# A change to a kernel

A Trainium2 kernel in raw Bass. Each change is traced through the code before it is run; then its result is given, and at the end why.

## The inputs

From the reference program:

~~~python
D_MODEL = 1024
BATCH = 1
SEQ = 512
DEPTH = 2
GRID_W = 64
Q_BLOCK = 128
ROPE_THETA = 10000.0
EPS = 1e-6
GQA_HEADS = 8
GQA_KV_HEADS = 2
GQA_GROUP = GQA_HEADS // GQA_KV_HEADS
GQA_HEAD_DIM = 64
GQA_WIDTH = GQA_HEADS * GQA_HEAD_DIM
GQA_KV_WIDTH = GQA_KV_HEADS * GQA_HEAD_DIM
MLA_HEADS = 8
MLA_Q_RANK = 256
MLA_KV_RANK = 128
MLA_NOPE_DIM = 64
MLA_ROPE_DIM = 32
MLA_V_DIM = 64
MLA_QK_DIM = MLA_NOPE_DIM + MLA_ROPE_DIM
MLA_WIDTH = MLA_HEADS * MLA_V_DIM
MIX_WIDTH = GQA_WIDTH + MLA_WIDTH
IN_SIZES = (GQA_WIDTH, GQA_KV_WIDTH, GQA_KV_WIDTH, MLA_Q_RANK, MLA_KV_RANK + MLA_ROPE_DIM)
IN_WIDTH = sum(IN_SIZES)
IN_OFFSETS = tuple(int(v) for v in np.cumsum(IN_SIZES)[:-1])
MEM_TOKENS = 256
MEM_HEADS = 4
MEM_HEAD_DIM = 128
MEM_WIDTH = MEM_HEADS * MEM_HEAD_DIM
N_EXPERTS = 16
EXPERT_FF = 512
EC_CAPACITY_FACTOR = 2
CTX_LEN = 256
N_GROUPS = 4
GROUP_W = D_MODEL // N_GROUPS
HEAD_DIM = 64
N_HEADS = GROUP_W // HEAD_DIM
NA_WIN_ROWS = 8
NA_WIN_COLS = 16
def setup_inputs(seed=0):
    out = dict(first_inputs(seed))
    for name, value in second_inputs(seed + 1).items():
        if name != "x":
            out[name + "_2"] = value
    return out
def setup_inputs(seed=0):
    import zlib
    import numpy as np
    out = dict(_drawn_inputs(seed))
    spreads = {}
    factors = {'gqa_q_norm': 3.982,
     'gqa_k_norm': 3.686,
     'mla_q_norm': 3.524,
     'out_norm_gqa': 2.927,
     'out_norm_mla': 3.155,
     'ln_mem': 8.0,
     'ln_mem_kv': 8.0,
     'ln_ffn': 3.695,
     'ln_final': 2.809,
     'norm1_g_2': 7.996,
     'norm2_g_2': 4.569,
     'na_rpb_2': 41.251,
     'sgu_ln_g_2': 8.0,
     'sgu_ln_b_2': 8.0,
     'sgu_b_2': 8.0,
     'diff_lq1_2': 8.0,
     'diff_lk1_2': 8.0,
     'diff_lq2_2': 8.0,
     'diff_lk2_2': 8.0,
     'diff_subln_g_2': 64.0,
     'final_g_2': 9.061}
    for name, (base, spread) in spreads.items():
        noise = np.random.default_rng([zlib.crc32(name.encode()), seed]).standard_normal(out[name].shape)
        drawn = base * np.exp(spread * noise) if base else spread * noise
        out[name] = __import__('jax').numpy.asarray(drawn.astype(out[name].dtype))
    for name, factor in factors.items():
        out[name] = (out[name] * factor).astype(out[name].dtype)
    return out
~~~

## The kernel

This version passes the check below. Parts that the changes do not touch are left out, as marked.

~~~python
import math
from contextlib import ExitStack
import numpy as np
import concourse.bass as bass
from concourse import mybir
from concourse.alu_op_type import AluOpType as ALU
F32 = mybir.dt.float32
F32R = mybir.dt.float32r
ACT = mybir.ActivationFunctionType
AX = mybir.AxisListType.X
ADD, MUL, SUB, MAX = ALU.add, ALU.mult, ALU.subtract, ALU.max
P = 128
D = 1024
KD = D // P
T = 512
TB = T // P
# ... lines 17 to 19 left out
HQ = 8
NOPE, ROPE = 64, 32
QK = NOPE + ROPE
EXPERTS, CAP, FF = 16, 64, 512
# ... lines 24 to 26 left out
GRID = 64
ROWS = T // GRID
# ... lines 29 to 34 left out
WINDOW = (0, 8, 24, 32)
WIDE = 32 * ROWS
# ... lines 37 to 63 left out
def constants():
# ... lines 65 to 83 left out
    def angles(dim, base=10000.0):
        axis = dim // 2
        inv = (f(base) ** (-np.arange(0, axis, 2, dtype=f) / f(axis))).astype(f)
        return np.concatenate([row[:, None] * inv, col[:, None] * inv], 1).astype(f)
    ag, am = angles(64), angles(32)
    tabs = np.zeros((P, 6, T), f)
    tabs[:, 0] = np.cos(ag).T[np.arange(P) % 32]
# ... lines 91 to 98 stand in the diff
    tabs[:, 5] = np.sin(am).T[pick]
    def dft(n):
        a = 2.0 * np.pi * ((np.arange(n)[:, None] * np.arange(n)[None, :]) % n) / n
        return np.cos(a), np.sin(a)
    def rows(a):
# ... lines 104 to 114 left out
    qc, kc = np.arange(GRID)[:, None], np.arange(GRID)[None, :]
# ... lines 116 to 119 left out
    slots = np.tile(np.arange(CAP, dtype=f), (P, 1))
    misc = np.concatenate([mask, slots], 1)
    return {"k_mats": mats, "k_tabs": tabs.reshape(P, -1), "k_fourier": fourier, "k_misc": np.ascontiguousarray(misc)}
def spans(n, width):
    return [(c, min(c + width, n)) for c in range(0, n, width)]
HEAD_ORDER = [h for j in range(4) for h in (j, 4 + j)]
# ... lines 126 to 132 stand in the diff
    "w_kv_b": [((0, 128), (0, 1024))],
    "w_q_b": [((0, 256), (0, 1024))],
    "w_o": [(ROWS_ALL, c) for c in spans(1024, 256)],
# ... lines 136 to 156 left out
    lead, (rows, cols) = a.shape[:-2], a.shape[-2:]
# ... lines 158 to 167 left out
        self.known, self.sems, self.at = known, sems, {}
    def put(self, key, value):
        assert key not in self.at, key
        self.at[key] = value
    def after(self, key):
        sem, value = self.known[key] if self.known is not None else ("tensor_step", 1)
        return self.sems[sem], value
class Done:
    def __init__(self, steps, name):
        self.steps, self.name, self.count = steps, name, 0
    def __call__(self, *keys):
        self.count += 1
        for key in keys:
# ... lines 181 to 190 left out
        self.steps, self.name, self.slots, self.n, self.owner, self.former = steps, name, slots, 0, {}, None
    def take(self, key):
        slot = self.n % len(self.slots)
        self.n += 1
        self.former = self.free(self.owner[slot]) if slot in self.owner else None
        self.owner[slot] = key
        self.steps.put(("slot", self.name, key), slot)
        return self.slots[slot]
# ... lines 199 to 206 left out
    def get(self, key):
        known = self.steps.known
        return self.slots[0 if known is None else known[("slot", self.name, key)]]
# ... lines 210 to 212 left out
    def free(self, key):
        return ("free", self.name, key)
def build(nc, A, known):
    ctx = ExitStack()
    with ctx:
        def sem(name):
            return ctx.enter_context(nc.semaphore(name))
# ... lines 220 to 222 left out
        after = st.after
# ... lines 224 to 238 left out
        def sb(name, n, dtype=F32, stack=ctx):
            return stack.enter_context(nc.sbuf_tensor(name, [P, n], dtype))
# ... lines 241 to 252 left out
        def rounded(name, at, n):
            with ExitStack() as place:
                if at:
                    sb(f"below_{name}", at, stack=place)
                return sb(name, n, F32R, stack=place)
# ... lines 258 to 271 left out
        class Carve:
            def __init__(self, at=0):
                self.at = at
            def __call__(self, *dims):
                n = int(np.prod(dims))
                self.at += n
                assert self.at <= ARENA, (self.at, ARENA)
                return self.shaped(arena[:, self.at - n:self.at], dims)
            def shaped(self, a, dims):
                if len(dims) == 2:
                    a = a.rearrange("p (a b) -> p a b", a=dims[0])
                elif len(dims) == 3:
                    a = a.rearrange("p (a b c) -> p a b c", a=dims[0], b=dims[1])
                return a
            def rounded(self, name, *dims):
                at = self.at
                self(*dims)
                return self.shaped(rounded(name, at, self.at - at)[:, :], dims)
            def ring(self, name, n, *dims):
                return Ring(st, name, [self(*dims) for _ in range(n)])
        PB = Ring(st, "PB", banks[0:6])
        PB.pairs = [p[:, :] for p in pairs[0:3]]
        PO = Ring(st, "PO", banks[6:8])
        W = Ring(st, "W", [w[:, :] for w in weights])
# ... lines 296 to 386 left out
        dims_of = {key: dims for key, _, dims in chunks}
        load_order = [key for key, _, _ in chunks]
        WF = lambda key: ("free", "W", key)
# ... lines 390 to 396 stand in the diff
                  dict(feat=1, wave=2, w_u=(0, 3), w_sv=(1, 4), w_out0=(2, 3), w_nq=(0, 4), w_nk=(2, 3), w_s=1, w_nv=(0, 4), w_out2=(1, 3),
                       w_dv=(2, 4), w_dq=(0, 3), w_dk=(1, 4), w_out1=(2, 3), w_out3=(0, 4))]
# ... lines 399 to 423 left out
        for n, key in enumerate(load_order):
# ... lines 425 to 466 left out
        for l in range(L):
            t = f".mix{l}"
            c = Carve()
            b = dict(TAB=c(4, T), H=c(KD, T))
            b["HL"] = Carve(4 * T).rounded(f"mix_low{l}", KD, T)
# ... lines 472 to 482 stand in the diff
            b = dict(V=c(2, 512), KT=c(4, CT), H=c(KD, T), QT=c(4, T), MR=c(KD, CT), MNH=c.rounded(f"mem_high{l}", KD, CT))
            b.update(HL=Carve(4 * T).rounded(f"mem_tokens_low{l}", KD, T), MNL=Carve(16 * T).rounded(f"mem_low{l}", KD, CT))
            c = Carve(26 * T)
            b.update(HH=c.rounded(f"mem_tokens_high{l}", KD, T), O=c(4, T), OH=c.rounded(f"mem_out_high{l}", 4, T),
# ... lines 487 to 517 left out
        for l in range(L):
# ... lines 519 to 542 left out
            b["STAGE"] = nc.dram_tensor(f"na_stage{l}", (T, 256), F32, kind="Internal").ap()
# ... lines 544 to 554 left out
            b["STAGE"] = [nc.dram_tensor(f"df_stage{l}_{j}", (4, P, T + CT), F32, kind="Internal").ap() for j in range(2)]
# ... lines 556 to 568 left out
        def blocks_of(kind, l, pairs, n):
            return [(kind, l, j, q) for j in pairs for q in range(n)]
# ... lines 571 to 578 stand in the diff
            return [u for j in range(2) for u in units("d", l, [j], TB) + (units("dc", l, [j], 2) if l == 0 else [])]
        DF_LAG = 2
        def df_ends(u):
            return u[4] == 1 and u[3] == (TB if u[0] == "d" else 2) - 1
# ... lines 583 to 585 left out
        def df_okey(u):
            return ("o" + u[0], u[1], u[2])
        block = ctx.enter_context(nc.Block())
# ... lines 589 to 597 left out
        def _(eng):
            for i in range(4):
                eng.dma_start(X[:, 2 * i:2 * i + 2, :], A["x"].rearrange("(k p) t -> p k t", p=P)[:, 2 * i:2 * i + 2, :]).then_inc(small["xin", i], 16)
            def stack(l, j):
                S, n = B["df", l], T + CT if l == 0 else T
                to = S["STAGE"][j]
                for i in range(2):
                    eng.wait_ge(*after(("dkh", l, j, i)))
                eng.dma_start(to[0], S["KH"][:, j, :].bitcast(F32)).then_inc(staged_sem[j], 16)
                for i in range(2):
                    eng.wait_ge(*after(("dkl", l, j, i)))
                eng.dma_start(to[1], S["KL"][:, j, :].bitcast(F32)).then_inc(staged_sem[j], 16)
                eng.wait_ge(*after(("dql", l, j)))
                eng.dma_start(to[2, :, 0:n], S["QH"][:, j, 0:n].bitcast(F32)).then_inc(staged_sem[j], 16)
                eng.dma_start(to[3, :, 0:n], S["QL"][:, j, 0:n].bitcast(F32)).then_inc(staged_sem[j], 16)
# ... lines 613 to 616 left out
                for r in range(2):
                    for s in range(2):
                        rows = slice(64 * r + 32 * s, 64 * r + 32 * s + 32)
                        eng.dma_start(S["KS"][j][rows, :, :].bitcast(F32), by_row[s]).then_inc(stacked_sem[j], 16)
                        eng.dma_start(S["QS"][j][rows, :, 0:n].bitcast(F32), by_row[2 + r][:, :, 0:n]).then_inc(stacked_sem[j], 16)
# ... lines 622 to 632 left out
        def _(eng):
            done = Done(st, "tensor_step")
            meet = done.meet
            def weight(key):
                assert key in slot_of and key not in used, key
                used.append(key)
                eng.wait_ge(*after(("w", key)))
                return as_dims(weights[slot_of[key]], dims_of[key])
            def weight_parts(key, ready="split"):
                assert key in slot_of and key not in used, key
                used.append(key)
                eng.wait_ge(*after((ready, key)))
                return [as_dims(a, dims_of[key]) for a in parts_of(key)]
# ... lines 646 to 673 left out
            def tile3(key, lhs, rhs, n=T, free=(), needs=()):
                o = PB.take(key)[:, 0:n]
                if PB.former:
                    eng.wait_ge(*after(PB.former))
                for k, ((ah, al), (bh, bl)) in enumerate(zip(lhs, rhs)):
                    if needs:
                        eng.wait_ge(*after(needs[k]))
                    mm(o, ah, bh, k == 0, False)
                    mm(o, ah, bl, False, False)
                    i = mm(o, al, bh, False, k == len(lhs) - 1)
                i.then_inc(*done(("out", key), *free))
# ... lines 685 to 687 left out
            def tile(key, lhs, rhs, n=T, rows=P, free=(), ring=PB, needs=()):
                o = ring.take(key)[0:rows, 0:n]
                if ring.former:
                    eng.wait_ge(*after(ring.former))
                for k, (a, b) in enumerate(zip(lhs, rhs)):
                    if needs:
                        eng.wait_ge(*after(needs[k]))
                    i = mm(o, a, b, k == 0, k == len(lhs) - 1)
                i.then_inc(*done(("out", key), *free))
# ... lines 697 to 768 left out
            def values(us, S, V, blocks, okey, first, last, q):
# ... lines 770 to 778 left out
                rows = P // n
# ... lines 780 to 788 left out
            def shares(okey, S, nq, heads):
                eng.wait_ge(*after(("rs", okey)))
                o = take_bank(("rb", okey))
                r = S["RS"].get(okey)
                rows = P // heads
                for q in range(nq):
                    for h in range(heads):
                        i = mm(o[rows * h:rows * h + rows, q * P:(q + 1) * P], r[:, q * heads + h:q * heads + h + 1].broadcast_to([P, rows]), mat("ident"))
                i.then_inc(*done(("out", ("rb", okey)), S["RS"].free(okey)))
# ... lines 798 to 815 left out
            for l in range(L):
# ... lines 817 to 826 left out
                wcur = [None]
# ... lines 828 to 852 left out
                def gqa_score(pu):
                    _, _, j, q = pu
# ... lines 855 to 858 left out
                    for n, (a, b) in enumerate(((high, high), (high, low), (low, high))):
                        for h in range(2):
                            r = slice(64 * h, 64 * h + 64)
                            i = mm(o[h], a[r, 1 + j, q * P:q * P + P], b[r, 0, :], n == 0, n == 2)
                            if n == 2:
# ... lines 864 to 884 stand in the diff
                        w = wcur[0] = weight_parts(("w_in", l, 4))
                        tile3(("ckv", l), halves(w, 0), HP)
                    if i == 2:
                        norm_sums(("ckv", l), S, range(1), 1, "one128")
                        tile3(("kr", l), halves(wcur[0], 1), HP, free=(WF(("w_in", l, 4)),))
# ... lines 890 to 901 stand in the diff
                              lambda pu: (gqa_score if pu[0] == "g" else mla_score)(pu),
                              lambda u, c: (S["VG"][:, c, 64 * u[4]:64 * u[4] + 64] if u[0] == "g"
                                            else S["VM"][:, c, 64 * (2 * u[2] + u[4]):64 * (2 * u[2] + u[4]) + 64]),
# ... lines 905 to 919 left out
                for m in range(4):
                    if m % 2 == 0:
                        w = weight_parts(("w_mkv", l, m // 2))
                    tile3(("mk", l, m), halves(w, m % 2), MP, CT,
                          needs=[("mnl", l, k) for k in range(KD)] if m == 0 else (), free=(WF(("w_mkv", l, m // 2)),) if m % 2 else ())
# ... lines 925 to 939 left out
                def mem_score(pu):
                    _, _, j, q = pu
                    eng.wait_ge(*after(("mqc", l, j)))
                    eng.wait_ge(*after(("mkc", l, j)))
                    tile(("S", pu + (0,)), [S["QT"][:, j, q * P:q * P + P]], [S["KT"][:, j, :]], n=CT)
# ... lines 945 to 1119 left out
            for l in range(L):
# ... lines 1121 to 1246 left out
                def na_score(pu):
                    kind, _, j, q = pu
                    at = q * P + (0 if kind == "n" else T)
                    keys = slice(ROWS * WINDOW[q], ROWS * WINDOW[q] + WIDE)
                    products = (("QH", "KH"), ("QH", "KL"), ("QL", "KH"))
                    o = [take_bank(("S", u)) for u in heads_of(pu)]
                    rows = [slice(64 * h, 64 * h + 64) for h in range(2)]
# ... lines 1254 to 1277 left out
                def df_score(u, half):
                    kind, _, j, q, h = u
# ... lines 1280 to 1366 left out
                for n, (kind, s, i) in enumerate(ff_chunks()):
# ... lines 1368 to 1399 left out
                    else:
                        hid = S["HID"].get((l, s))
                        for m in range(4 * i, 4 * i + 4):
                            c = slice(P * (m % 4), P * (m % 4) + P)
                            for part, cols, N, tag in parts:
# ... lines 1405 to 1407 left out
                                tile3(("f2" + part, l, s, m), [(wh[:, k, c], wl[:, k, c]) for k in range(4)],
                                      [(hid[:, k, cols], hid[:, 4 + k, cols]) for k in range(4)], N,
                                      free=((WF(key),) if end else ()) + ((S["HID"].free((l, s)),) if end and i else ()),
                                      needs=[("hid", l, s, k) for k in range(4)] if m == 0 else ())
# ... lines 1412 to 1425 left out
        def _(eng):
# ... lines 1427 to 1451 left out
            def copy(dst, key, src, *keys, ring=PB, **k):
                eng.wait_ge(*after(("out", key)))
                act(dst, src, **k).then_inc(*done(ring.free(key), *keys))
# ... lines 1455 to 1479 left out
            def shares(okey, S, nq):
                b = S["RB"].take(okey)
                if S["RB"].former:
                    eng.wait_ge(*after(S["RB"].former))
                copy(b[:, 0:nq * P], ("rb", okey), PB.get(("rb", okey))[:, 0:nq * P], ("rbc", okey))
# ... lines 1485 to 1494 left out
            def split_high(key):
                eng.wait_ge(*after(("w", key)))
                if high_former[key]:
                    eng.wait_ge(*after(high_former[key]))
                act(parts_of(key)[0], raw_of(key)).then_inc(*done(("high", key)))
            def round_tiles(dst, src, needs, keys):
                for k, (a, b) in enumerate(zip(dst, src)):
                    eng.wait_ge(*after(needs(k)))
                    act(a, b).then_inc(*done(keys(k)))
# ... lines 1504 to 1511 left out
            for l in range(L):
# ... lines 1513 to 1519 left out
                def high(t):
                    eng.wait_ge(*after(("rope", l, t)))
                    act(S["H5R"][:, t, :], S["TA"].get(("g", l, t))).then_inc(*done(("high5", l, t)))
# ... lines 1523 to 1525 left out
                for t in range(5):
# ... lines 1527 to 1530 left out
                    if t in (1, 3):
                        split_high(("w_in", l, 3 + t // 2))
                    if t >= 2:
# ... lines 1534 to 1540 stand in the diff
                    eng.wait_ge(*after(("out", ("cq", l, j))))
                squares(("cq", l), S, [PB.get(("cq", l, j)) for j in range(2)])
                high(4)
                def mla_prep(h):
                    q = S["QM"].take((l, h))
# ... lines 1546 to 1558 stand in the diff
                def out_squares(n, br):
                    squares((br, l), S, [H[:, n * 4 + j, :] for j in range(4)], needs=lambda j: (br + "c", l, j))
                def mix_between(i):
# ... lines 1562 to 1565 left out
                    if i == 2:
                        root(("ckv", l), S)
# ... lines 1568 to 1583 stand in the diff
                out_squares(1, "om")
                M = B["mem", l]
# ... lines 1586 to 1602 left out
                eng.wait_ge(*after(("qmr", l, HQ - 1)))
# ... lines 1604 to 1749 left out
            for l in range(L):
# ... lines 1751 to 1839 left out
                keys = [k for j in range(2) for k in ([(("su", l, j), T)] + ([(("su", l, j, "c"), CT)] if both else []))]
# ... lines 1841 to 2062 left out
        def _(eng):
# ... lines 2064 to 2098 left out
            def apply(tag, S, src, dst, gains, names, n=T, ring=PO, frees=()):
                y = rstd(tag, S, ring, n)
                for k in range(len(src)):
                    keys = names(k) + ((S["Y"].free(tag),) if k == len(src) - 1 else ()) + (tuple(frees[k]) if frees else ())
# ... lines 2103 to 2109 left out
                    eng.tensor_reduce(s[:, 0:1], PB.get(("S", u))[:, 0:n], AX, MAX, negate=True).then_inc(*done(("nb", u)))
# ... lines 2111 to 2120 left out
            def shares(okey, S, us):
                for u in us:
                    eng.wait_ge(*after(("e", u)))
                r = S["RS"].get(okey)[:, 0:4 if okey[0] in ("onc", "odc", "ox") else 8]
                eng.reciprocal(r, r).then_inc(*done(("rs", okey)))
# ... lines 2126 to 2149 left out
            def split_low(key):
                eng.wait_ge(*after(("high", key)))
                high, low = parts_of(key)
                tt(low, raw_of(key), high, SUB).then_inc(*done(("split", key)))
# ... lines 2154 to 2157 left out
            def add_x(stage, m, key):
                eng.wait_ge(*after(("out", key)))
                tt(X[:, m, :], X[:, m, :], PB.get(key), ADD).then_inc(*done(PB.free(key), ("x", stage, m)))
            for l in range(L):
                S = B["mix", l]
                H, tag = S["H"], ("mix", l)
                if l == 0:
                    a = S["AC"].get(tag)
                    for k in range(1, summed_first(tag)):
# ... lines 2167 to 2169 left out
                        tt(a, a, squares_of(tag, S).get((tag, k)), ADD).then_inc(*done(squares_of(tag, S).free((tag, k)), *((("summed", tag),) if k == summed_first(tag) - 1 else ())))
# ... lines 2171 to 2181 left out
                def gqa_norm(t):
                    q = S["QN"].take(("g", l, t))
                    if S["QN"].former:
                        eng.wait_ge(*after(S["QN"].former))
                    apply(("g", l, t), S, [PB.get(("raw", l, t))], [q], lambda k: v1("gqa_q" if t else "gqa_k", l), lambda k: (("qn", l, t),),
                          frees=[(PB.free(("raw", l, t)),)])
                def gqa_rope(t):
# ... lines 2189 to 2191 left out
                    tt(S["TBB"], PO.get(key), S["TAB"][:, 1, :], MUL).then_inc(*done(PO.free(key)))
                    eng.wait_ge(vector_step, done.count)
                    eng.wait_ge(*after(("ta", ("g", l, t))))
                    tt(a, a, S["TBB"], ADD).then_inc(*done(("rope", l, t), S["QN"].free(("g", l, t))))
                    eng.wait_ge(vector_step, done.count)
                def low(t):
                    eng.wait_ge(*after(("high5", l, t)))
                    tt(S["L5R"][:, t, :], S["TA"].get(("g", l, t)), S["H5R"][:, t, :], SUB).then_inc(*done(("low", l, t), S["TA"].free(("g", l, t))))
                for t in range(5):
                    gqa_norm(t)
                    if t in (2, 4):
                        split_low(("w_in", l, 2 + t // 2))
                    if t:
                        gqa_rope(t - 1)
# ... lines 2206 to 2224 stand in the diff
                def out_norm(n, br):
                    t = [H[:, 4 * n + j, :] for j in range(4)]
                    apply((br, l), S, t, t, lambda k: v1("out_g" if n == 0 else "out_m", l, k), lambda k: (("on", l, 4 * n + k),))
                def mix_between(i):
# ... lines 2229 to 2234 left out
                    if i == 4:
                        eng.wait_ge(*after(("krc", l)))
                        tt(S["TBB"][R, :], K[E, :], S["TAB"][E, 3, :], MUL).then_inc(*done())
                        tt(K[R, :], K[R, :], S["TAB"][R, 2, :], MUL).then_inc(*done())
# ... lines 2239 to 2252 stand in the diff
                out_norm(1, "om")
                out_low(1)
# ... lines 2255 to 2293 left out
                eng.tensor_reduce(S["RAW"], PO.get(("lg", l)).rearrange("p (c g e) -> p c e g", c=TB, g=4)[:, :, 0:EXPERTS + 1, :], AX, ADD).then_inc(*done(PO.free(("lg", l)), ("raw", l)))
# ... lines 2295 to 2314 left out
                E = slice(0, EXPERTS)
# ... lines 2316 to 2419 left out
            def mod_norm(n, l, S, H, both, parts=None, then=None):
                for r in range(2 if both else 1):
# ... lines 2422 to 2424 left out
                    R = B["df", l] if tag[0] == "n2x" else S
# ... lines 2426 to 2449 left out
            for l in range(L):
# ... lines 2451 to 2531 left out
                keys = []
# ... lines 2533 to 2620 left out
                            eng.tensor_reduce(s[:, 0:1], PB.get(("S", u))[:, 0:CT], AX, MAX, negate=True).then_inc(*done(("nb", u)))
                            continue
                        eng.wait_ge(*after(("bl", u)))
                        eng.tensor_tensor_reduce(p, PB.get(("S", u)), S["BM"].get(u), -1.0, 3.0e38, ADD, ALU.min,
                                                 s[:, 0:1]).then_inc(*done(PB.free(("S", u)), S["BM"].free(u), ("nb", u)))
# ... lines 2626 to 2633 left out
                def df_rope(n, j):
# ... lines 2635 to 2639 left out
                    keys = (("dqc", l, j, 0), S["TA"].free((l, n, j))) if n == "dq" else (("drope", l, n, j),)
# ... lines 2641 to 2657 left out
                def df_join(u):
                    n = T + CT if u[0] == "d" else CT
                    s, at = S["ST"].get(u), 2 * u[3] + u[4]
                    eng.wait_ge(*after(("e", u, 1)))
                    eng.reciprocal(s[:, 3:4], s[:, 2:3]).then_inc(*done())
                    eng.wait_ge(vector_step, done.count)
                    stt(s[:, 4:5], s[:, 3:4], S["RS"].get(df_okey(u))[:, at:at + 1], LAM[l][:, 4:5], MUL, MUL).then_inc(*done())
                    eng.wait_ge(vector_step, done.count)
                    p, q = S["PR"].get((u, 0))[:, 0:n], S["PR"].get((u, 1))[:, 0:n]
                    stt(p, q, s[:, 4:5], p, MUL, ADD).then_inc(*done(("p", u), S["ST"].free(u), S["PR"].free((u, 1))))
                def df_post(j, i):
# ... lines 2669 to 2674 left out
                    stt(n, ring.get(("ms", tag))[:, 0:(T, CT)[i]], EPS, n, ADD, MUL).then_inc(*done(ring.free(("ms", tag)), ("stepped", tag)))
                def df_gain(j, i):
# ... lines 2677 to 2679 left out
                    stt(y, n, 1.5, y, ADD, MUL).then_inc(*done())
# ... lines 2681 to 2695 left out
                for i in range(len(us) + DF_LAG + 2):
                    if i == df_post_at(l)[0, 1] + 3:
                        branch_low(3, [0])
                    if i == len(us) + 1:
# ... lines 2700 to 2705 stand in the diff
                        if n and i == n + 1 + j and side <= both:
# ... lines 2707 to 2717 stand in the diff
                        out_scaled(df_okey(u), S, (T, CT)[c], S["YG"][:, u[2], (slice(0, T), slice(T, T + CT))[c]], ("od2", l, u[2], c))
                if both:
                    branch_low(3, [1], [0])
                    split_low(("ff1", l, 0, 0))
# ... lines 2722 to 2741 left out
                for n, (kind, s, i) in enumerate(order):
# ... lines 2743 to 2747 left out
                    if kind == "ff1":
                        for m in range(2 * i, 2 * i + 2):
# ... lines 2750 to 2752 left out
                            tt(hid[:, 4 + m, 0:N], t[:, 0:N], hid[:, m, 0:N], SUB).then_inc(*done(("hid", l, s, m), S["RT"].free((l, s, m))))
                        continue
                    for m in range(4 * i, 4 * i + 4):
                        key = ("f2", l, s, m)
                        eng.wait_ge(*after(("out", key)))
                        stt(X[:, m, :], PB.get(key), ADA[l][:, 40 + m, 0:1], X[:, m, :], MUL, ADD).then_inc(*done(PB.free(key), *((("x", ("ff", l), m),) if s == SLABS - 1 else ())))
                        if both and not (s == SLABS - 1 and i):
                            key = ("f2c", l, s, m)
                            eng.wait_ge(*after(("out", key)))
                            stt(C[:, m, :], PB.get(key)[:, 0:CT], ADA[l][:, 40 + m, 1:2], C[:, m, :], MUL, ADD).then_inc(*done(PB.free(key), *((("c", ("ff", l), m),) if s == SLABS - 1 else ())))
# ... lines 2763 to 2765 left out
                def add_context(ms):
                    for m in ms:
                        key = ("f2c", 0, SLABS - 1, m)
                        eng.wait_ge(*after(("out", key)))
                        stt(C[:, m, :], PB.get(key)[:, 0:CT], ADA[0][:, 40 + m, 1:2], C[:, m, :], MUL, ADD).then_inc(*done(PB.free(key), ("c", ("ff", 0), m)))
# ... lines 2771 to 2776 left out
        def _(eng):
# ... lines 2778 to 2781 left out
            def cosine(key, rkey, S, tab_c, rows=P, ring="QR"):
                eng.wait_ge(*after(key))
                a = S["TA"].take(rkey)[0:rows, :]
                if S["TA"].former:
                    eng.wait_ge(*after(S["TA"].former))
                eng.tensor_tensor(a, S[ring].get(rkey)[0:rows, :], tab_c[0:rows, :], MUL).then_inc(*done(("ta", rkey)))
                eng.wait_ge(pool_step, done.count)
            def add_square(S, tag, n, k):
# ... lines 2790 to 2794 left out
                eng.tensor_tensor(a, a, squares_of(tag, S).get((tag, k))[:, 0:n], ADD).then_inc(*done(squares_of(tag, S).free((tag, k)), *((("summed", tag),) if last else ())))
# ... lines 2796 to 2800 left out
            def context_low(l):
                S, cols = B["four", l], slice(T, T + CT)
                for k in range(KD):
                    eng.wait_ge(*after(("hs", ("n1c", l), k)))
                    eng.tensor_tensor(S["HT"][:, k, cols], S["H"][:, k, cols], S["HI"][:, k, cols], SUB).then_inc(*done(("h2", ("n1c", l), k)))
            for l in range(L):
# ... lines 2807 to 2809 left out
                eng.dma_start(S["TAB"], A["k_tabs"].rearrange("p (a t) -> p a t", a=6)[:, 0:4, :]).then_inc(small[("tab1", l)], 16)
                eng.wait_ge(*after(("tab1", l)))
# ... lines 2812 to 2823 stand in the diff
                add_squares(S, [(("mn", l), CT)])
                add_squares(S, [(("mem", l), T)])
# ... lines 2826 to 2832 left out
                for c in range(TB):
                    for kh in range(2):
                        cols = slice(512 * kh, 512 * kh + 512)
                        eng.wait_ge(*after(("hnc", l, c, kh)))
                        eng.tensor_tensor(S["HNL"][:, c, cols], S["HN"][:, c, cols], S["HNH"][:, c, cols], SUB).then_inc(*done(("hnl", l, c, kh)))
# ... lines 2838 to 2847 left out
            for l in range(L):
# ... lines 2849 to 2864 left out
                for n, u in enumerate(units("n", l, range(2), TB)):
                    _, _, j, q, h = u
# ... lines 2867 to 2936 left out
WEIGHTS = ["w_in", "w_q_b", "w_kv_b", "w_o", "w_mem_q", "w_mem_kv", "w_mem_o", "w_router", "w_gate", "w_up", "w_down",
           "ada_w_2", "w_in_2", "w_out_2", "w_ff1_2", "w_ff2_2"]
def kernel(**inputs):
    import concourse.bacc as bacc
# ... lines 2941 to 2946 stand in the diff
    laid["w_router"][:, D:, EXPERTS] = 1.0 / D
    arrays = {n: in_blocks(n, laid[n] if n in laid else v[n]) for n in WEIGHTS}
# ... lines 2949 to 2963 left out
    _, steps = program(None)
# ... lines 2965 to 2968 left out
~~~

## The check

Each version is built for the chip and then run in the instruction-level simulator with its race detector on. The run must end, and the outputs must be finite and agree with the reference within bounds. A version can fail by a data race, a semaphore race, a deadlock, NaN or inf, wrong values, a read of memory that it has not written, or a refusal by the build. The simulator fills memory that was never written with NaN and refuses most reads of bytes that still belong to an earlier tile.

## Change 1, to the kernel above

~~~diff
--- before.py
+++ after.py
@@ -91,8 +91,10 @@
     tabs[:, 1] = np.sin(ag).T[np.arange(P) % 32]
     tabs[:, 2] = 1.0
     tabs[64:96, 2] = np.cos(am).T[np.arange(32) % 16]
-    tabs[96:112, 3] = -np.sin(am).T
-    tabs[112:128, 3] = np.sin(am).T
+    tabs[32:64, 2] = tabs[64:96, 2]
+    for b in (0, 96):
+        tabs[b:b + 16, 3] = -np.sin(am).T
+        tabs[b + 16:b + 32, 3] = np.sin(am).T
     p = np.arange(P)
     pick = ((p // 16) % 2) * 8 + p % 8
     tabs[:, 4] = np.cos(am).T[pick]
@@ -126,7 +128,10 @@
 HEAD_ROWS = np.concatenate([np.arange(64 * h, 64 * h + 64) for h in HEAD_ORDER])
 SWAPPED = np.concatenate([np.arange(16, 32), np.arange(16)])
 IN_COLS = np.concatenate([np.arange(512, 640), HEAD_ROWS, np.arange(640, 1184), 1152 + SWAPPED])
-QB_COLS = np.concatenate([np.concatenate([np.arange(QK * h, QK * h + QK), QK * h + NOPE + SWAPPED]) for h in range(HQ)])
+QB_COLS = np.concatenate([np.concatenate([np.arange(QK * h, QK * h + QK), QK * h + NOPE + SWAPPED] if h % 2 == 0 else
+                                         [QK * h + NOPE + SWAPPED, np.arange(QK * h + NOPE, QK * h + QK), np.arange(QK * h, QK * h + NOPE)])
+                          for h in range(HQ)])
+KVB_COLS = np.concatenate([np.arange(P * h + NOPE * z, P * h + NOPE * z + NOPE) for z in range(2) for h in range(HQ)])
 ROWS_ALL = (0, D)
 CUTS = {
     "w_in": [(ROWS_ALL, c) for c in spans(1280, 256)],
@@ -390,7 +395,7 @@
         HIGH_SLOTS = (5, 6, 7)
         LOADED = [i for i in range(NW) if i not in HIGH_SLOTS]
         BLOCK_LOADED, BLOCK_HIGH = (0, 1, 2), (3, 4)
-        is_split = lambda key: key[0] in ("w_in", "w_o", "w_mkv", "w_mq", "w_mo", "ff1", "ff2") + IN_BLOCK
+        is_split = lambda key: key[0] in ("w_in", "w_kv_b", "w_q_b", "w_o", "w_mkv", "w_mq", "w_mo", "ff1", "ff2") + IN_BLOCK
         IN_BLOCK = ("w_four", "w_u", "w_sv", "w_nq", "w_nk", "w_nv", "w_dv", "w_dq", "w_dk", "w_out")
         PLACES = [dict(feat=1, wave=2, w_u=(0, 3), w_sv=(1, 4), w_out0=(0, 3), w_nq=(1, 4), w_nk=(0, 3), w_s=2, w_nv=(1, 4), w_out2=(0, 3),
                        w_dv=(1, 4), w_dq=(2, 3), w_dk=(0, 4), w_out1=(1, 3), w_out3=(2, 4)),
@@ -472,11 +477,18 @@
             b["HH"] = Carve(26 * T).rounded(f"mix_high{l}", KD, T)
             b["OH"] = Carve(12 * T).rounded(f"out_high_g{l}", 4, T), Carve(26 * T).rounded(f"out_high_m{l}", 4, T)
             b["H5R"], b["L5R"] = c.rounded(f"gqa_high{l}", 5, T), c.rounded(f"gqa_low{l}", 5, T)
-            b.update(VG=c(TB, P), CQ=c(2, T), CKV=c(T), QM=c.ring("QM" + t, 4, T), KM=c.ring("KM" + t, 4, T), VM=c(TB, 512), KR=c(T),
+            b.update(VG=c(TB, P), CQ=c(2, T), CKV=c(T), QM=c.ring("QM" + t, 4, T), KM=c(4, T), VM=c(TB, 512), KR=c(T),
                      QN=c.ring("QN" + t, 2, T), TA=c.ring("TA" + t, 2, T), TBB=c(T))
             b.update(common(c, t))
             b.update(paired(c, t, T, 4, (2, 2)))
             b["SQW"] = Ring(st, "SQW" + t, [b["H"][:, k, :] for k in range(KD)])
+            b["CKH"], b["CQH"] = Carve(9 * T).rounded(f"latent_key_high{l}", T), Carve(10 * T).rounded(f"latent_query_high{l}", 2, T)
+            b["CQL"], b["CKL"] = Carve(23 * T).rounded(f"latent_query_low{l}", 2, T), Carve(25 * T).rounded(f"latent_key_low{l}", T)
+            b["QML"], b["KML"] = Carve(26 * T).rounded(f"mla_query_low{l}", 4, T), Carve(30 * T).rounded(f"mla_key_low{l}", 4, T)
+            b["ZERO"] = b["QN"].slots[1], b["TA"].slots[1]
+            b["KMH"] = Carve(39 * T).rounded(f"mla_key_high{l}", 4, T)
+            spare = [b["L5R"][:, i, :] for i in range(1, 5)] + [Carve(at * T).rounded(f"mla_query_high{l}_{at}", T) for at in (22, 38)]
+            b["QMH"] = [spare[i] for i in (0, 1, 2, 3, 4, 5, 2, 3)]
             B["mix", l] = b
             t = f".mem{l}"
             c = Carve()
@@ -571,8 +583,16 @@
         def heads_of(pu):
             return [pu + (h,) for h in range(1 if pu[0] == "x" else 2)]
         NG = 4 * TB
-        VM_AT = 4
-        PREP_AT = [NG - 4, NG - 2] + [NG + 4 * j + 2 * h for j in range(3) for h in range(2)]
+        VM_AT = 6
+        PREP_AT = {NG - 7: (0,), NG - 5: (1,), NG - 3: (2,), NG - 1: (3,), NG + 4: (4, 5), NG + 8: (6, 7)}
+        MIX_SPLITS = {6: ("w_q_b",), 10: ("w_o", 0), NG + 11: ("w_o", 1), NG + 14: ("w_o", 2)}
+        def mix_split(i, l):
+            name, *block = MIX_SPLITS[i]
+            return (name, l, *block)
+        def rope_rows(h):
+            return slice(64, 96) if h % 2 == 0 else slice(32, 64)
+        def nope_rows(h):
+            return slice(0, 64) if h % 2 == 0 else slice(64, 128)
         def na_blocks(l):
             return blocks_of("n", l, range(2), TB) + (blocks_of("nc", l, range(2), 2) if l == 0 else [])
         def df_units(l):
@@ -864,21 +884,27 @@
                                 i.then_inc(*done(("out", ("S", pu + (h,)))))
                 def mla_prep(h):
                     if h == 0:
-                        wcur[:] = [weight(("w_q_b", l)), wcur[1]]
-                    wq, wkv = wcur
-                    eng.wait_ge(*after(("cqn", l)))
-                    tile(("qm", l, h), [wq[:, k, P * h:P * h + P] for k in range(2)], [S["CQ"][:, k, :] for k in range(2)],
-                         free=(WF(("w_q_b", l)),) if h == HQ - 1 else ())
-                    eng.wait_ge(*after(("ckvn", l)))
-                    tile(("km", l, h), [wkv[:, P * h:P * h + NOPE]], [S["CKV"]], rows=NOPE,
-                         free=(WF(("w_kv_b", l)),) if h == HQ - 1 else ())
+                        wcur[:] = [weight_parts(("w_q_b", l)), wcur[1]]
+                    (qh, ql), (kh, kl) = wcur
+                    at = slice(P * h, P * h + P)
+                    tile3(("qm", l, h), [(qh[:, k, at], ql[:, k, at]) for k in range(2)], [(S["CQH"][:, k, :], S["CQL"][:, k, :]) for k in range(2)],
+                          free=(WF(("w_q_b", l)),) if h == HQ - 1 else (), needs=[("cql", l, k) for k in range(2)])
+                    if h % 2 == 0:
+                        at = slice(NOPE * h, NOPE * h + P)
+                        tile3(("km", l, h // 2), [(kh[:, at], kl[:, at])], [(S["CKH"], S["CKL"])],
+                              free=(WF(("w_kv_b", l)),) if h == HQ - 2 else (), needs=[("ckvl", l)])
                 def mla_score(pu):
                     _, _, j, q = pu
+                    at = slice(q * P, q * P + P)
                     for u in heads_of(pu):
                         h = 2 * j + u[4]
-                        eng.wait_ge(*after(("qmr", l, h)))
-                        tile(("S", u), [S["QM"].get((l, h))[0:QK, q * P:q * P + P]], [S["KM"].get((l, h))[0:QK, :]],
-                             free=(S["QM"].free((l, h)), S["KM"].free((l, h))) if q == TB - 1 else ())
+                        eng.wait_ge(*after(("kmr", l, h % 4)))
+                        eng.wait_ge(*after(("kml", l, h)))
+                        eng.wait_ge(*after(("qml", l, h)))
+                        r = slice(0, QK if h % 2 == 0 else P)
+                        query = S["QMH"][h][r, at], S["QML"][r, h % 4, at]
+                        keys = S["KMH"][r, h % 4, :], S["KML"][r, h % 4, :]
+                        tile3(("S", u), [query], [keys], free=(S["QM"].free((l, h)), ("keys_dead", l, h)) if q == TB - 1 else ())
                 def mix_between(i):
                     if i == 1:
                         norm_sums(("cq", l), S, range(2), 2, "one256")
@@ -890,12 +916,12 @@
                     if VM_AT <= i < VM_AT + TB:
                         c = i - VM_AT
                         if c == 0:
-                            eng.wait_ge(*after(("ckvn", l)))
-                            wcur.append(weight(("w_kv_b", l)))
-                        wkv = wcur[1]
-                        tile(("vm", l, c), [S["CKV"][:, c * P:c * P + P]], [wkv.rearrange("p (h x) -> p h x", x=P)[:, :, NOPE:P]])
-                    if i in PREP_AT:
-                        mla_prep(PREP_AT.index(i))
+                            wcur.append(weight_parts(("w_kv_b", l)))
+                        kh, kl = wcur[1]
+                        at = slice(c * P, c * P + P)
+                        tile3(("vm", l, c), [(S["CKH"][:, at], S["CKL"][:, at])], [(kh[:, 512:1024], kl[:, 512:1024])], needs=[("ckvl", l)])
+                    for h in PREP_AT.get(i, ()):
+                        mla_prep(h)
                     if i == NG + 6:
                         norm_sums(("og", l), S, range(4), 4, "one512")
                 attend_blocks(blocks_of("g", l, range(4), TB) + blocks_of("m", l, range(4), TB), S,
@@ -1534,7 +1560,7 @@
                         high(t - 2)
                 copy(S["KR"], ("vt", l), PB.get(("vt", l)), ("vtc", l))
                 root(("g", l, 4), S)
-                split_high(("w_o", l, 0))
+                split_high(("w_kv_b", l))
                 high(3)
                 copy(S["VG"], ("vg", l), PB.get(("vg", l)).rearrange("p (c v) -> p c v", c=TB), ("vgc", l))
                 for j in range(2):
@@ -1546,13 +1572,25 @@
                     if S["QM"].former:
                         eng.wait_ge(*after(S["QM"].former))
                     copy(q, ("qm", l, h), PB.get(("qm", l, h)), ("qr", l, h), scale=QK ** -0.5)
-                    m = S["KM"].take((l, h))
-                    if S["KM"].former:
-                        eng.wait_ge(*after(S["KM"].former))
-                    copy(m[0:NOPE, :], ("km", l, h), PB.get(("km", l, h))[0:NOPE, :])
-                    eng.wait_ge(*after(("ks", l)))
-                    act(m[64:96, :], S["KR"][64:96, :]).then_inc(*done(("kmr", l, h)))
-                    eng.wait_ge(scalar_step, done.count)
+                    if h % 2 == 0:
+                        eng.wait_ge(*after(("out", ("km", l, h // 2))))
+                        for z in (h, h + 1):
+                            if z >= 4:
+                                eng.wait_ge(*after(("keys_dead", l, z - 4)))
+                            r = nope_rows(z)
+                            act(S["KMH"][r, z % 4, :], PB.get(("km", l, h // 2))[r, :]).then_inc(*done(("kmh", l, z)))
+                def mla_high(h):
+                    eng.wait_ge(*after(("qmr", l, h)))
+                    if h < 4:
+                        eng.wait_ge(*after(("out", ("S", ("g", l, h, TB - 1, 1)))))
+                    elif h == 4:
+                        eng.wait_ge(*after(("out", ("og", l, 3))))
+                    elif h == 5:
+                        for z in range(4):
+                            eng.wait_ge(*after(("kmr", l, z)))
+                    else:
+                        eng.wait_ge(*after(("keys_dead", l, h - 4)))
+                    act(S["QMH"][h], S["QM"].get((l, h))).then_inc(*done(("qmh", l, h)))
                 def round_outputs(n):
                     round_tiles([S["OH"][n][:, j, :] for j in range(4)], [H[:, 4 * n + j, :] for j in range(4)],
                                 lambda j: ("on", l, 4 * n + j), lambda j: ("onh", l, 4 * n + j))
@@ -1568,16 +1606,28 @@
                         copy(S["KR"][64:128, :], ("kr", l), PB.get(("kr", l))[64:128, :], ("krc", l))
                     if VM_AT <= i < VM_AT + TB:
                         copy(S["VM"][:, i - VM_AT, :], ("vm", l, i - VM_AT), PB.get(("vm", l, i - VM_AT)))
-                    if i in PREP_AT:
-                        mla_prep(PREP_AT.index(i))
+                    if i == 3:
+                        eng.wait_ge(*after(("ckvn", l)))
+                        act(S["CKH"], S["CKV"]).then_inc(*done(("ckvh", l)))
+                    if i == 4:
+                        for k in range(2):
+                            act(S["CQH"][:, k, :], S["CQ"][:, k, :]).then_inc(*done(("cqh", l, k)))
+                    if i == 5:
+                        eng.wait_ge(*after(("ks", l)))
+                        for z in range(4):
+                            act(S["KMH"][rope_rows(z), z, :], S["KR"][64:96, :]).then_inc(*done(("krh", l, z)))
+                    for h in PREP_AT.get(i - 2, ()):
+                        mla_high(h)
+                    for h in PREP_AT.get(i, ()):
+                        mla_prep(h)
                     if i == NG + 4:
                         out_squares(0, "og")
                     if i == NG + 7:
                         root(("og", l), S)
                     if i == NG + 9:
                         round_outputs(0)
-                    if i in (6, 10):
-                        split_high(("w_o", l, (i - 2) // 4))
+                    if i in MIX_SPLITS:
+                        split_high(mix_split(i, l))
                 okey = lambda pu: ("o" + pu[0], l, pu[2])
                 attend_blocks(blocks_of("g", l, range(4), TB) + blocks_of("m", l, range(4), TB), S, lambda pu: exps(pu, S, T, okey), lambda pu: TB,
                               okey, lambda pu: TB, mix_between)
@@ -2206,19 +2256,28 @@
                     if t >= 2:
                         low(t - 2)
                 gqa_rope(4)
-                split_low(("w_o", l, 0))
+                split_low(("w_kv_b", l))
                 low(3)
                 low(4)
                 R, E, K = slice(64, 96), slice(96, 128), S["KR"]
                 def mla_rope(h):
-                    q = S["QM"].get((l, h))
+                    q, to = S["QM"].get((l, h)), rope_rows(h)
+                    swapped = slice(96, 128) if h % 2 == 0 else slice(0, 32)
                     eng.wait_ge(*after(("qr", l, h)))
-                    tt(S["TBB"][R, :], q[E, :], S["TAB"][E, 3, :], MUL).then_inc(*done())
+                    tt(S["TBB"][to, :], q[swapped, :], S["TAB"][swapped, 3, :], MUL).then_inc(*done())
                     eng.wait_ge(vector_step, done.count)
                     eng.wait_ge(*after(("qc", l, h)))
-                    eng.wait_ge(*after(("kmr", l, h)))
-                    tt(q[R, :], q[R, :], S["TBB"][R, :], ADD).then_inc(*done(("qmr", l, h)))
+                    tt(q[to, :], q[to, :], S["TBB"][to, :], ADD).then_inc(*done(("qmr", l, h)))
                     eng.wait_ge(vector_step, done.count)
+                def keys_low(h):
+                    key = ("km", l, h // 2)
+                    for z in (h, h + 1):
+                        r = nope_rows(z)
+                        eng.wait_ge(*after(("kmh", l, z)))
+                        tt(S["KML"][r, z % 4, :], PB.get(key)[r, :], S["KMH"][r, z % 4, :], SUB).then_inc(*done(("kml", l, z), *((PB.free(key),) if z % 2 else ())))
+                def mla_low(h):
+                    eng.wait_ge(*after(("qmh", l, h)))
+                    tt(S["QML"][:, h % 4, :], S["QM"].get((l, h)), S["QMH"][h], SUB).then_inc(*done(("qml", l, h)))
                 def out_low(n):
                     low_tiles([S["HL"][:, 4 * n + j, :] for j in range(4)], [H[:, 4 * n + j, :] for j in range(4)], [S["OH"][n][:, j, :] for j in range(4)],
                               lambda j: ("onh", l, 4 * n + j), lambda j: ("onl", l, 4 * n + j))
@@ -2239,14 +2298,31 @@
                         eng.wait_ge(vector_step, done.count)
                         tt(K[R, :], K[R, :], S["TBB"][R, :], ADD).then_inc(*done(("ks", l)))
                         eng.wait_ge(vector_step, done.count)
-                    if i - 1 in PREP_AT:
-                        mla_rope(PREP_AT.index(i - 1))
+                    if i == 5:
+                        eng.wait_ge(*after(("ckvh", l)))
+                        tt(S["CKL"], S["CKV"], S["CKH"], SUB).then_inc(*done(("ckvl", l)))
+                        for z in (1, 3):
+                            eng.memset(S["KM"][0:32, z, :], 0.0).then_inc(*done())
+                            eng.memset(S["ZERO"][z // 2][0:32, :], 0.0).then_inc(*done())
+                    if i == 6:
+                        for k in range(2):
+                            eng.wait_ge(*after(("cqh", l, k)))
+                            tt(S["CQL"][:, k, :], S["CQ"][:, k, :], S["CQH"][:, k, :], SUB).then_inc(*done(("cql", l, k)))
+                        for z in range(4):
+                            eng.wait_ge(*after(("krh", l, z)))
+                            tt(S["KML"][rope_rows(z), z, :], K[R, :], S["KMH"][R, 0, :], SUB).then_inc(*done(("kmr", l, z)))
+                    for h in PREP_AT.get(i - 3, ()):
+                        mla_low(h)
+                    for h in PREP_AT.get(i - 1, ()):
+                        mla_rope(h)
+                        if h % 2 == 0:
+                            keys_low(h)
                     if i == NG + 8:
                         out_norm(0, "og")
                     if i == NG + 10:
                         out_low(0)
-                    if i in (7, 11):
-                        split_low(("w_o", l, (i - 3) // 4))
+                    if i - 1 in MIX_SPLITS:
+                        split_low(mix_split(i - 1, l))
                 okey = lambda pu: ("o" + pu[0], l, pu[2])
                 attend_blocks(blocks_of("g", l, range(4), TB) + blocks_of("m", l, range(4), TB), S, lambda pu: tops(pu, S, T), lambda pu: TB, okey, lambda pu: TB,
                               lambda pu: (H[:, (0 if pu[0] == "g" else 4) + pu[2], :], ("o" + pu[0] + "c", l, pu[2])), mix_between)
@@ -2700,6 +2776,11 @@
                         split_low(("w_out", l, 3))
                     if i < len(us):
                         df_top(us[i], 0)
+                    if 1 <= i <= len(us):
+                        u = us[i - 1]
+                        df_join(u)
+                        if df_ends(u):
+                            shares(df_okey(u), S, [])
                     for (j, side), n in df_post_at(l).items():
                         if n and i == n + j and side <= both:
                             df_post(j, side)
@@ -2707,11 +2788,6 @@
                             df_gain(j, side)
                     if i < len(us):
                         df_top(us[i], 1)
-                    if 1 <= i <= len(us):
-                        u = us[i - 1]
-                        df_join(u)
-                        if df_ends(u):
-                            shares(df_okey(u), S, [])
                     if DF_LAG + 1 < i and df_ends(us[i - DF_LAG - 2]):
                         u = us[i - DF_LAG - 2]
                         c = int(u[0] == "dc")
@@ -2812,12 +2888,13 @@
                 for t in range(5):
                     cosine(("qn", l, t), ("g", l, t), S, S["TAB"][:, 0, :], ring="QN")
                 for h in range(HQ):
-                    q = S["QM"].get((l, h))[64:96, :]
+                    r = rope_rows(h)
+                    q = S["QM"].get((l, h))[r, :]
                     eng.wait_ge(*after(("qr", l, h)))
-                    eng.tensor_tensor(q, q, S["TAB"][64:96, 2, :], MUL).then_inc(*done(("qc", l, h)))
+                    eng.tensor_tensor(q, q, S["TAB"][r, 2, :], MUL).then_inc(*done(("qc", l, h)))
                     eng.wait_ge(pool_step, done.count)
-                    if h == 2:
-                        eng.wait_ge(*after(("out", ("S", ("g", l, 3, TB - 1, 1)))))
+                    if h == 4:
+                        eng.wait_ge(*after(("out", ("S", ("m", l, 0, TB - 1, 1)))))
                         eng.dma_start(B["mem", l]["MR"], A["mem"].rearrange("(k p) t -> p k t", p=P)).then_inc(small[("mem", l)], 16)
                     if h == 4:
                         add_squares(S, [(("og", l), T)])
@@ -2941,6 +3018,7 @@
     from concourse.bass_utils import run_bass_kernel_spmd as run
     v = {n: np.asarray(a) for n, a in inputs.items()}
     laid = {"w_in": np.concatenate([v["w_in"][..., IN_COLS[:1152]], np.zeros((L, D, 64), np.float32), v["w_in"][..., IN_COLS[1152:]]], -1), "w_q_b": v["w_q_b"][..., QB_COLS],
+            "w_kv_b": v["w_kv_b"][..., KVB_COLS],
             "w_o": np.concatenate([v["w_o"][:, HEAD_ROWS], v["w_o"][:, 512:]], 1)}
     laid["w_router"] = np.zeros((L, D + P, 32), np.float32)
     laid["w_router"][:, :D, :EXPERTS] = v["w_router"]
~~~

### Trace

1. Hunks in order.
- Tables: `tabs[32:64, 2]` gets cos; `tabs[0:32, 3]` gets ∓sin.
- `QB_COLS`: odd heads become swapped, rope, nope. `KVB_COLS`: all key columns, then all value columns.
- `is_split` gains `w_kv_b`, `w_q_b`.
- Arena: `KM` is now plain; new float32r aliases `CKH`, `CQH`, `CQL`, `CKL`, `QML`, `KML`, `KMH`, `QMH`, plus `ZERO`.
- Schedule: `VM_AT` 6, `PREP_AT`, `MIX_SPLITS`.
- Tensor: `mla_prep`, `mla_score` and `vm` use `tile3`.
- Scalar: high parts, `mla_high`.
- Vector: low parts, memsets, `mla_rope` rows by parity.
- `df_join` moves above `df_top(us[i], 1)`.
- Pool: rope rows by parity; the `MR` load moves to h == 4.
- Host: `w_kv_b` reordered.

2. Arena map in units of T. TAB 0-4, H 4-12, H5R 12-17, L5R 17-22, VG 22, CQ 23-25, CKV 25, QM 26-30, KM 30-34, VM 34-38, KR 38, QN 39-41, TA 41-43, TBB 43. The new names land as follows: CKH 9 and CQH 10-12 (H tiles 5-7), CQL on CQ, CKL on CKV, QML on QM, KML on KM, KMH on QN and TA. So `ZERO[0]` (40) is KMH slot 1 and `ZERO[1]` (42) is KMH slot 3. QMH: h0-3 at 18-21, h4 at 22 (VG), h5 at 38 (KR), h6 and h7 at 20 and 21. No growth in space.

3. Layouts. `km` pair h//2 takes columns 64h to 64h+128: rows 0:64 are head h and rows 64:128 head h+1, matching `nope_rows`. An odd query has swapped 0:32, rope 32:64, nope 64:128. An odd key has zeros 0:32, rope 32:64, nope 64:128, contracted over all 128 rows. Values sit in columns 512:1024 with head h at 64h, as `VM` is read. These agree.

4. Operand partitions. In `mla_rope` for odd h the input pairs start at (0, 0) and then (32, 32). The key-low subtract takes `K[R, :]` and `S["KMH"][R, 0, :]`, both starting at 64; slot 0 holds the same rounded values as every z. The Trainium skill, "VectorE: DVE Perf Modes", says the back end refuses SBUF inputs with different start partitions, and none differ here. `keys_low` has one PSUM input. Pool touches only SBUF.

5. Are the zero rows ordered before Tensor reads them? The memsets run at Vector i=5, and `kmr` is raised by later Vector instructions at i=6. `mla_score` waits on `("kmr", l, h % 4)`, a higher count of the same step semaphore, so they are covered. Earlier users of QN slot 1 and TA slot 1 include these: Scalar `high(3)` and Vector `low(3)` read TA, and Tensor and Pool read QN. The `high5`, `ta` and `out` waits of the GQA preamble precede i=5 on Vector. The memsets write under the float32 name and the matmul reads under the float32r name; what the simulator makes of that depends on code that is left out.

6. Scalar i=4 reads `S["CQ"]` with no wait of its own. The former Tensor wait on `("cqn", l)` is gone. Scalar i=3 waits on `("ckvn", l)`. Tensor forms the `cq` sums at i=1 and the `ckv` sums at i=2, so Vector's `cq` apply should come before its `ckv` apply, and the counting semaphore would then cover `cqn`. Vector lines 2229-2234 are left out.

7. Scalar i=5 writes KMH slots after `("ks", l)`, which Vector raises at i=4, after `low(3)` and `low(4)`, the last TA reads. That closes the overwrite. CKH and CQH overlay H 5-7; GQA outputs go to H 0-3, and `om` j=1 reaches H5 only late. The last `mla_prep` (6, 7) is issued by Tensor at i=24. Is H5 written before `km` pair 3 has read CKH? Block j=1 scores run near i=20-23 and its output follows its `shares` matmul. Whether that matmul follows the i=24 hook in Tensor order is decided in `attend_blocks`, left out.

8. QM ring, NG=16. Preps: h0 at 9, h1 at 11, h2 at 13, h3 at 15, (4, 5) at 20, (6, 7) at 24. At i=20 h4 takes slot 0, freed at the score of (m, 0, q=3), block 19. Tensor issues that score with no dependence on Scalar's i=20 hook. `mla_low` subtracts in place after `qmh`.

9. `mla_high` waits. h0 runs at i=11 and waits on the score of (g, 0, 3), block 3: met, and L5R slot 1 is dead. h3 runs at 17 and waits on block 15. h4 runs at 22 and waits on `("out", ("og", l, 3))`; GQA values for block 15 read VG before that output. h5 overwrites KR after all four `kmr`. h6 and h7 wait on `keys_dead` 2 and 3. Each overwrite has its wait.

10. Is there a cycle for heads 4 and 5? Tensor prep at 20, Scalar copy at 20, Vector rope at 21, Scalar high at 22, Vector low at 23. The score of block 24 needs `qml` 4 and 5. If Tensor issues the score of block n no more than one step ahead of hook n, Vector's hook 23 needs only earlier scores. For heads 6 and 7: low at 27, score at block 28, the same margin. For head 2: low at 16, score at 20. The old code roped h4 at 21 and h5 at 23 for block 24, so Vector hook 23 was already the latest producer. The margin is unchanged in index.

11. PB ring, six banks. `km` banks are held until Vector `keys_low` one step later. At i=20 Tensor takes three banks: qm4, km2, qm5. Scalar order at hook 20 is copy qm4, wait km2, `keys_dead` 0 and 1, copy qm5. With two score banks per block in flight, the third take waits on the bank taken six takes earlier, freed by earlier exps. At i=9 `vm` c=3, qm0 and km0 also make three. Scalar reads km then Vector reads it: for z=h Vector waits only on `("kmh", l, h)` and reads rows 0:64 while Scalar may read rows 64:128 of the same bank. The Trainium skill, "PSUM — Partial Sum Buffer", states that different quadrants of one bank do not collide, though a detector working by whole bank could object.

12. Pool at h == 4. `MR` spans 18-26 in the mem map (V 2, KT 2, H 8, QT 4 gives 16, so MR is 16-20). Corrected: MR covers 16-20, that is H5R slot 4 and L5R slots 0-2, hence QMH h0 (18) and h1 (19). The wait on score (m, 0, 3, head 1) follows their last reads. h6 and h7 use 20 and 21, outside MR. `OH[0]` at 12-16 is unaffected. `MNL` at 16T belongs to later stages.

13. High slots for the weight splits: five more ordered splits share three slots, with `high_former` computed in lines left out. The order kv_b, q_b, w_o 0, then w_o 1 at i=27 and w_o 2 at i=30 follows the frees of kv_b and q_b at Tensor i=24.

14. `df_join` move. It waits on `("e", u, 1)` of unit i-1, whose `df_top(…, 1)` was issued in the prior trip. It keeps its own waits; its final `stt` is now followed by `shares`, `df_post`, `df_gain` or `df_top`, which use other buffers.

15. Weighing. No fault is certain on the printed lines. The riskiest accesses are the `km` bank read by two engines on different quadrants, the CKH overlay of H5, and the unwaited `CQ` read, closed by `eng.wait_ge(*after(("ckvn", l)))`. A pass is forecast, with a data race the likeliest alternative.

Verdict before the run: it passes the check (chance of passing: 57 in 100).

### Result

The version read memory that it had not written, or went out of bounds.

~~~text
RuntimeError: Attempt to read data for sbuf tensor mla_key_high0 (id: 63) accessed memory that's potentially conflicting with
  - arena (line 245, 
~~~

## Trying a fix

Step 5 left open the two names of the zero rows. The message names `mla_key_high0` (id 63), read over bytes held by `arena` (line 245; text cut there), which fits the `ZERO` memsets. The `S["KM"]` memset repeats the slip for `KML`. Both need writes under their read names.

~~~diff
--- before.py
+++ after.py
@@ -486,5 +486,4 @@
             b["CQL"], b["CKL"] = Carve(23 * T).rounded(f"latent_query_low{l}", 2, T), Carve(25 * T).rounded(f"latent_key_low{l}", T)
             b["QML"], b["KML"] = Carve(26 * T).rounded(f"mla_query_low{l}", 4, T), Carve(30 * T).rounded(f"mla_key_low{l}", 4, T)
-            b["ZERO"] = b["QN"].slots[1], b["TA"].slots[1]
             b["KMH"] = Carve(39 * T).rounded(f"mla_key_high{l}", 4, T)
             spare = [b["L5R"][:, i, :] for i in range(1, 5)] + [Carve(at * T).rounded(f"mla_query_high{l}_{at}", T) for at in (22, 38)]
@@ -2303,6 +2302,6 @@
                         tt(S["CKL"], S["CKV"], S["CKH"], SUB).then_inc(*done(("ckvl", l)))
                         for z in (1, 3):
-                            eng.memset(S["KM"][0:32, z, :], 0.0).then_inc(*done())
-                            eng.memset(S["ZERO"][z // 2][0:32, :], 0.0).then_inc(*done())
+                            for to in (S["KML"], S["KMH"]):
+                                tt(to[0:32, z, :], S["TAB"][0:32, 1, :], S["TAB"][0:32, 1, :], SUB).then_inc(*done())
                     if i == 6:
                         for k in range(2):
~~~

Subtracting a loaded, finite table from itself gives exact zeros, and the output goes straight into the float32r tensors that `mla_score` reads. There are still four instructions at the same point, so counts and the cover by `kmr` stay as they were, and no space is added. The table was already read by Vector in `gqa_rope`. The main risk is a second fault that the stopped run hid, such as the shared `km` bank or the H5 overlay. Chance of passing: 77 in 100.

The patched version passed the check.

The pass bears out the cause and shows that both sets of zero rows are accepted once they are written through `KMH` and `KML`. The patched version was not run on a chip. For the data the patch only quiets the check: the same zeros reach the same addresses at the same point. It gives up no overlap and no part of the change, and both places are mended, though neither half was tested alone.

## Why change 1 failed

`rounded` returns `sb(name, n, F32R, stack=place)`, its own `sbuf_tensor` laid over the arena. By the last sentence of the check, bytes last written through an `arena` slice are refused to a reader of that tensor. The order of the writes does not matter here, and the wait on `("kmr", l, h % 4)` already gave it.

Under `KMH`, slots 1 and 3 got rows 32:64 (`krh`) and 64:128 (`kmh`) only, while `mla_score` reads `slice(0, P)` for odd h. The message gives no instruction; the reader is likely `mm(o, ah, bh, k == 0, False)` for head 1.

Before the change Scalar alone filled `KM` and Tensor read `[0:QK, :]` of it, all through `arena` slices, with no zero rows.

Both the failing and the patched version store zeros at the same addresses, ordered before the score. By the code only the checker objects; a chip was not run.

The trace in hindsight. Step 5 reached the fault and dropped it: "what the simulator makes of that depends on code that is left out." It treated the two names as a dtype matter and checked only ordering.

The deciding code is printed: the body of `rounded`, and the check's sentence on bytes of an earlier tile. Listing the writers of slot 1 by tensor name would have shown the gap. Step 15 left this out of its ranking, and its "No fault is certain on the printed lines" is wrong for the same reason.

Step 13's "five more ordered splits" is wrong: only `w_kv_b` and `w_q_b` are new. The risks in step 15 (the `km` bank, `CKH` over H tile 5, the `CQ` read) stand unchanged in the patched version, which passed.

To carry over. When a change lays a new tensor over an existing buffer, list for every row range that is read who wrote it under the reader's own tensor, padding and zero fills included. A memset through the old view leaves those bytes with the old tensor.
